# A change to a kernel

A Trainium2 kernel in raw Bass. Each change is traced through the code before it is run; then its result is given, and at the end why.

## The inputs

From the reference program:

~~~python
D_MODEL = 1024
BATCH = 1
SEQ = 1024
DEPTH = 2
GRID_W = 64
D_ATTN = D_MODEL // 2
D_HGRN = D_MODEL // 4
D_CONV = D_MODEL - D_ATTN - D_HGRN
HEAD_DIM = 64
N_HEADS = D_ATTN // HEAD_DIM
N_KV_HEADS = 2
KV_GROUP = N_HEADS // N_KV_HEADS
ROPE_THETA = 10000.0
Q_BLOCK = 128
HGRN_HEAD_DIM = 64
HGRN_HEADS = D_HGRN // HGRN_HEAD_DIM
HGRN_CHUNK = 64
F_MIN = 1e-6
CONV_WIDTH = 31
CONV_PAD = (CONV_WIDTH - 1) // 2
D_FF = ((8 * D_MODEL // 3 + 255) // 256) * 256
EPS = 1e-6
LN_EPS = 1e-5
SPLITS = (D_ATTN, N_KV_HEADS * HEAD_DIM, N_KV_HEADS * HEAD_DIM,
          D_HGRN, D_HGRN, D_HGRN, D_HGRN, D_HGRN, D_CONV, D_CONV)
D_IN_PROJ = int(sum(SPLITS))
SPLIT_IDX = tuple(int(c) for c in np.cumsum(SPLITS)[:-1])
kernel_name = "hybrid_attn_hgrn2_conformer_encoder"
_drawn_inputs = setup_inputs
def setup_inputs(seed: int = 0) -> dict:
    key = jax.random.key(seed)
    ks = jax.random.split(key, 24)
    f32 = jnp.float32
    def gain(k, shape):
        return 1.0 + 0.02 * jax.random.normal(k, shape, f32)
    def bias(k, shape):
        return 0.02 * jax.random.normal(k, shape, f32)
    def dense(k, shape, fan_in):
        return jax.random.normal(k, shape, f32) * fan_in ** -0.5
    return {
        "x": jax.random.normal(ks[0], (BATCH, SEQ, D_MODEL), f32),
        "mix_norm_w": gain(ks[1], (DEPTH, D_MODEL)),
        "w_in": dense(ks[2], (DEPTH, D_MODEL, D_IN_PROJ), D_MODEL),
        "q_norm_w": gain(ks[3], (DEPTH, HEAD_DIM)),
        "k_norm_w": gain(ks[4], (DEPTH, HEAD_DIM)),
        "hgrn_lb_logits": 0.5 * jax.random.normal(ks[5], (DEPTH, 2, D_HGRN), f32),
        "hgrn_gnorm_w": gain(ks[6], (DEPTH, HGRN_HEAD_DIM)),
        "conv_dw_w": dense(ks[7], (DEPTH, CONV_WIDTH, D_CONV), CONV_WIDTH),
        "conv_dw_b": bias(ks[8], (DEPTH, D_CONV)),
        "conv_ln_w": gain(ks[9], (DEPTH, D_CONV)),
        "conv_ln_b": bias(ks[10], (DEPTH, D_CONV)),
        "conv_pw_w": dense(ks[11], (DEPTH, D_CONV, D_CONV), D_CONV),
        "conv_pw_b": bias(ks[12], (DEPTH, D_CONV)),
        "attn_out_norm_w": gain(ks[13], (DEPTH, D_ATTN)),
        "conv_out_norm_w": gain(ks[14], (DEPTH, D_CONV)),
        "w_out": dense(ks[15], (DEPTH, D_MODEL, D_MODEL), D_MODEL),
        "ffn_norm_w": gain(ks[16], (DEPTH, D_MODEL)),
        "w_gate": dense(ks[17], (DEPTH, D_MODEL, D_FF), D_MODEL),
        "w_up": dense(ks[18], (DEPTH, D_MODEL, D_FF), D_MODEL),
        "w_down": dense(ks[19], (DEPTH, D_FF, D_MODEL), D_FF),
    }
def setup_inputs(seed=0):
    import zlib
    import numpy as np
    out = dict(_drawn_inputs(seed))
    spreads = {}
    factors = {'q_norm_w': 4.278,
     'k_norm_w': 4.7,
     'hgrn_gnorm_w': 8.0,
     'conv_ln_w': 4.287,
     'conv_ln_b': 4.122,
     'attn_out_norm_w': 3.235,
     'conv_out_norm_w': 5.447,
     'ffn_norm_w': 3.748,
     'conv_pw_b': 4.9}
    for name, (base, spread) in spreads.items():
        noise = np.random.default_rng([zlib.crc32(name.encode()), seed]).standard_normal(out[name].shape)
        drawn = base * np.exp(spread * noise) if base else spread * noise
        out[name] = __import__('jax').numpy.asarray(drawn.astype(out[name].dtype))
    for name, factor in factors.items():
        out[name] = (out[name] * factor).astype(out[name].dtype)
    return out
~~~

## The kernel

This version passes the check below. Parts that the changes do not touch are left out, as marked.

~~~python
from contextlib import ExitStack
import numpy as np
import concourse.bass as bass
from concourse import mybir
ALU = mybir.AluOpType
ACT = mybir.ActivationFunctionType
AX = mybir.AxisListType
F32 = mybir.dt.float32
F32R = mybir.dt.float32r
U8 = mybir.dt.uint8
U32 = mybir.dt.uint32
BF16 = mybir.dt.bfloat16
P = 128
DEPTH = 2
S = 1024
D = 1024
KT = D // P
HALF = 512
HD = 64
D_ATTN, D_HGRN, D_CONV = 512, 256, 256
# ... lines 21 to 25 left out
D_FF = 2816
FT = D_FF // P
EPS, LN_EPS, F_MIN = 1e-6, 1e-5, 1e-6
C = 128
NC = S // C
# ... lines 31 to 34 left out
IN_ORDER = (18, 16, 19, 17,
# ... lines 36 to 39 left out
JOB_QKV, JOB_GATE, JOB_QV, JOB_G = 4, 10, 14, 18
GROUPS = (8, 8, 6)
N_IN, N_OUT = len(IN_ORDER), D // P
JOBS = N_IN + N_OUT + sum(2 * g + N_OUT for g in GROUPS)
JOB_OUT = N_IN
JOB_FFN = JOB_OUT + N_OUT
W8_PER_LAYER = JOBS - N_OUT
VC = {}
# ... lines 48 to 54 left out
def build(nc, x_in, w8, w6, vecs, lb_in, pw_in, consts, cos_sin_in, masks_in, y):
    with ExitStack() as ctx:
        base = [16512]
        def at(name, offset, shape, dt=F32):
            return nc.alloc_sbuf_tensor_at(name, shape, dt, offset=offset)
        def sb(name, shape, dt=F32, size=4):
            off = base[0]
            n = size
            for d in shape[1:]:
                n *= d
            base[0] += (n + 31) // 32 * 32
            return at(name, off, shape, dt)
        def sem(name):
            return ctx.enter_context(nc.semaphore(name))
        X0 = base[0]
        X = sb("x_res", [P, KT, S])
        H0 = base[0]
        HH = sb("h_hi", [P, KT, S], F32R)
        HL = sb("h_lo", [P, KT, S], F32R)
        WR = sb("w_raw", [P, 2, KT, P])
        WH = sb("w_hi", [P, 2, KT, P], F32R)
        WL = sb("w_lo", [P, 2, KT, P], F32R)
        cst = sb("consts", [P, NCONST])
        vec_all = sb("vec_all", [P, DEPTH, NVEC])
        vec = sb("vec", [P, NVEC])
        pw_all = sb("pw_all", [P, DEPTH, 2 * D_CONV])
        pw = sb("pw", [P, 2, D_CONV])
        masks = sb("masks", [P, 2, 3, C], U8, 1)
        keep = sb("keep", [P, S], BF16, 2)
        lbl = sb("lb_logits", [P, DEPTH, 4])
        lb_all = sb("lb_all", [P, DEPTH, 8])
        lb = sb("lb", [P, 8])
        small = sb("small", [P, 16])
        negmax = sb("negmax", [P, 64])
# ... lines 89 to 94 stand in the diff
        AH = at("act_hi", A0, [P, 8, S], F32R)
        AL = at("act_lo", A0 + 32768, [P, 8, S], F32R)
        T0 = at("tmp0", A0 + 65792, [P, S])
        T1 = at("tmp1", A0 + 65792 + 4096, [P, S])
# ... lines 99 to 106 stand in the diff
        SF = at("gate_b", A0 + 8448, [P, 4, S])
        SN = at("gate_k", A0 + 8448 + 16384, [P, 4, S])
        QV = at("hgrn_qv", A0 + 8448 + 32768, [P, 4, S])
        G = at("hgrn_g", A0 + 8448 + 49152, [P, 2, S])
        QKV = at("qkv", X0, [P, 6, S])
        CA = at("conv_acc", X0 + 24576, [P, 2, S])
        RQ = at("rope_rs", A0, [P, S])
        RT = at("rope_t", A0 + 4096, [P, S])
        RQ2 = at("rope_sq", A0 + 8448 + 49152 + 4096, [P, S])
        CSQ = at("conv_sq", A0, [P, 2, S])
        CR = at("conv_rs", A0 + 65792, [P, S])
        off = H0
        EX, TOK, MS = [], [], []
        for b in range(4):
            EX.append(at(f"ex{b}", off, [P, SLOTS, 2, C])); off += SLOTS * 1024
            TOK.append(at(f"tok{b}", off, [P, 2, 2, C])); off += 2048
            MS.append(at(f"ms{b}", off, [P, 2, 2, C])); off += 2048
        off = H0 + 65536 - 8192
        HO = at("hgrn_o", off, [P, 2, S])
# ... lines 126 to 138 left out
        MIX = [(4 + t, HO[:, t, :]) for t in range(2)] + [(6 + t, CA[:, t, :]) for t in range(2)] + \
              [(t, QKV[:, t, :]) for t in range(4)]
        B01 = ctx.enter_context(nc.psum_tensor("b01", [P, 2, HALF], F32))
        B23 = ctx.enter_context(nc.psum_tensor("b23", [P, 2, HALF], F32))
        B45 = ctx.enter_context(nc.psum_tensor("b45", [P, 2, HALF], F32))
        B67 = ctx.enter_context(nc.psum_tensor("b67", [P, 2, HALF], F32))
        JP = (B01, B23)
        def flat(t):
            return t[:, :, :].rearrange("p a b -> p (a b)")
# ... lines 148 to 150 left out
        s_raw = [sem("w_raw_even"), sem("w_raw_odd")]
        s_whi = sem("w_hi_done")
        s_split = sem("w_split")
        s_job = sem("job_done")
        s_free = [sem("psum_even_free"), sem("psum_odd_free")]
        s_acc = sem("sumsq_ready")
# ... lines 157 to 162 stand in the diff
        s_ah = sem("act_hi_done")
        s_al = sem("act_lo_done")
        s_small = sem("small_ready")
        s_lbe = sem("lb_exp")
        s_passed = sem("waits_passed")
        s_rope = sem("cos_sin_loaded")
# ... lines 169 to 198 left out
        s_ml = sem("mix_lo")
# ... lines 200 to 210 left out
        s_ri = sem("attn_rinv")
        s_pn = sem("attn_p_pool")
        s_pm = sem("attn_p_dve")
        s_pt = sem("attn_pt")
        s_pth = sem("attn_pt_hi")
        s_ptl = sem("attn_pt_lo")
# ... lines 217 to 223 stand in the diff
                    s_oo]
        def tokens(j, b):
            n, d = 2 * j + b // 2, b % 2
            start = n * C if d == 0 else S - C - n * C
            return start, start + C - 1 if d == 0 else start
        def halves(ap, size, d, later):
# ... lines 230 to 234 left out
        def _(sp):
            sp.dma_start(X[:, :, :], x_in).then_inc(s_x, 16)
# ... lines 237 to 239 left out
            for s in counters:
                sp.sem_inc(s, 1)
            def load(src, slot, kt, job):
                sp.wait_ge(s_split, job + 1)
# ... lines 244 to 252 left out
            with sp.Fori(0, DEPTH) as l:
                stream(l, N_IN, 0, l * W8_PER_LAYER, w8)
                stream(l, 2, JOB_OUT, l * W8_PER_LAYER + JOB_OUT, w8)
                sp.wait_ge(s_ml, (l + 1) * 8 + 1)
                sp.wait_ge(s_xst, l * 128 + 16)
                sp.dma_start(X[:, :, :], y).then_inc(s_x, 16)
                stream(l, W8_PER_LAYER - JOB_OUT - 2, JOB_OUT + 2, l * W8_PER_LAYER + JOB_OUT + 2, w8)
                stream(l, N_OUT, W8_PER_LAYER, l * N_OUT, w6)
            sp.wait_ge(s_split, DEPTH * JOBS + 1)
            sp.dma_start(WR[:, 0, :, :], w8[0].rearrange("p (k c) -> p k c", k=KT)).then_inc(s_raw[0], 16)
            sp.wait_ge(s_xst, 16 + DEPTH * 128)
            sp.wait_ge(s_split, DEPTH * JOBS + 3)
        @block.gpsimd
        def _(pool):
            pool.memset(small[:, 8:9], 0.0).then_inc(s_split, 1)
            pool.memset(small[:, 9:10], 0.0).then_inc(s_split, 1)
            def split(slot, job):
                pool.wait_ge(s_whi, job + 2)
# ... lines 271 to 282 stand in the diff
                def exponents(j, b):
                    start, last = tokens(j, b)
                    d = b % 2
                    f = SF[:, 2 * d:2 * d + 2, bass.ds(start, C)]
                    blocks = f.rearrange("p t (n q) -> p t n q", q=LEAF)
                    mid = LEAF // 2 - 1 + d
                    pool.tensor_tensor(EX[b][:, K_LEAF, :, :].rearrange("p t (n q) -> p t n q", q=LEAF),
                                       blocks[:, :, :, mid:mid + 1].to_broadcast([P, 2, C // LEAF, LEAF]), blocks,
                                       ALU.subtract)
                    pool.tensor_tensor(EX[b][:, K_END, :, :],
                                       SF[:, 2 * d:2 * d + 2, bass.ds(last, 1)].to_broadcast([P, 2, C]), f,
                                       ALU.subtract).then_inc(s_pd, 1)
                def keys(j, b):
                    start, _ = tokens(j, b)
                    d, tok = b % 2, bass.ds(start, C)
                    k = SN[:, 2 * d:2 * d + 2, tok]
                    pool.wait_ge(s_he, l * STEPS + 4 * j + b + 2)
                    pool.sem_inc(s_passed, 1)
# ... lines 301 to 311 left out
                def step(j, b, ahead):
                    if b + 3 < ahead:
                        pool.wait_ge(s_ho, l * STEPS + 4 * j + b + 1)
                        pool.sem_inc(s_passed, 1)
# ... lines 316 to 318 left out
                with pool.Fori(0, STEPS // 4 - 1) as j:
# ... lines 320 to 323 left out
                for u in range(16):
                    n = u * 4
                    pool.wait_ge(s_ri, l * 64 + n + 2)
                    pool.sem_inc(s_passed, 1)
                    pool.tensor_scalar(PB[:, u % 2, 0, :], PB[:, u % 2, 0, :], rinv[:, n:n + 1], None,
                                       ALU.mult).then_inc(s_pn, 1)
# ... lines 330 to 344 stand in the diff
        @block.scalar
        def _(act):
            def round_hi(slot, job, count, done):
                act.wait_ge(s_raw[slot], count)
                act.wait_ge(s_job, done + 1)
                act.copy(WH[:, slot, :, :], WR[:, slot, :, :]).then_inc(s_whi, 1)
            round_hi(0, 0, 16, 0)
            def next_hi(par, pair, job):
                act.wait_ge(s_job, job + 1)
                if par == 0:
                    act.wait_ge(s_raw[1], (pair + 1) * 16)
                    act.copy(WH[:, 1, :, :], WR[:, 1, :, :]).then_inc(s_whi, 1)
# ... lines 357 to 364 stand in the diff
                        act.wait_ge(s_job, job + 2)
# ... lines 366 to 372 stand in the diff
            def residual_square(l, done, first, store):
                def evac(j, par, ps):
                    i = done + 2 * j + par
                    tile = X[:, bass.ds(2 * j + par, 1), :].rearrange("p o s -> p (o s)")
                    act.wait_ge(s_free[par], l * (JOBS // 2) + first // 2 + j + 2)
                    act.wait_ge(s_acc, i + 1)
                    act.activation(SQ[:, :], tile, ACT.Square).then_inc(s_sq, 1)
                    if store:
                        act.dma_start(y[:, bass.ds(2 * j + par, 1), :].rearrange("p o s -> p (o s)"),
# ... lines 382 to 384 left out
            act.dma_start(y, X[:, :, :]).then_inc(s_xst, 16)
            act.wait_ge(s_small, 2)
            for k in range(KT):
                if k > 0:
                    act.wait_ge(s_acc, k + 1)
                act.activation(SQ[:, :], X[:, k, :], ACT.Square).then_inc(s_sq, 1)
# ... lines 391 to 402 stand in the diff
                job_pairs(l, JOB_QKV, JOB_GATE - JOB_QKV, to_qkv, to_qkv)
                def rope_square(t):
                    act.wait_ge(s_rst, l * 5 + t + 1)
                    act.activation(RQ2[:, :], QKV[:, t, :], ACT.Square).then_inc(s_rsq, 1)
                def rope_root(t):
                    act.wait_ge(s_rst, l * 5 + t + 2)
                    act.wait_ge(s_rn, l * 5 + t + 1)
                    act.activation(RQ[:, :], flat(B45), ACT.Sqrt, bias=small[:, 2:3] if t < 4 else small[:, 1:2],
                                   scale=1.0 if t < 4 else 1.0 / HD).then_inc(s_rrt, 1)
                for job in range(JOB_GATE, N_IN):
                    par = job % 2
                    next_hi(par, l * (JOBS // 2) + job // 2, l * JOBS + job)
                    if job == JOB_GATE + 1:
                        act.wait_ge(s_dw, (l + 1) * 2 * CONV_WIDTH + 1)
                    if JOB_GATE < job <= JOB_GATE + 5:
                        rope_root(job - JOB_GATE - 1)
# ... lines 419 to 424 left out
                    if job == 17:
                        act.wait_ge(s_ct, l * 4 + 3)
                        act.activation(CR[:, :], flat(B45), ACT.Sqrt, bias=small[:, 3:4],
                                       scale=1.0 / D_CONV).then_inc(s_ca, 1)
                        act.wait_ge(s_gf, l + 2)
                        act.activation(SF[:, :, :], SF[:, :, :], ACT.Ln).then_inc(s_gl, 1)
                    if job == 18:
                        act.wait_ge(s_cv, l * 3 + 3)
                        for t in range(2):
                            ins = act.activation(CA[:, t, :], CA[:, t, :], ACT.Silu,
                                                 bias=vec[:, VC["lnb"] + t:VC["lnb"] + t + 1])
                        ins.then_inc(s_ca, 1)
                    if job == 19:
                        act.wait_ge(s_ct, l * 4 + 4)
                        for t, ps in ((0, B45), (1, B67)):
                            bias = vec[:, VC["pwb"] + t:VC["pwb"] + t + 1]
# ... lines 441 to 443 left out
                    act.wait_ge(s_job, l * JOBS + job + 2)
                    ps = flat(JP[par])
                    if job < JOB_QV:
                        act.activation(SF[:, job - JOB_GATE, :], ps, ACT.Sigmoid)
                        act.activation(SN[:, job - JOB_GATE, :], ps, ACT.Sigmoid, scale=-1.0).then_inc(s_free[par], 1)
                    elif job < JOB_G:
                        act.copy(QV[:, job - JOB_QV, :], ps).then_inc(s_free[par], 1)
                    else:
                        act.activation(G[:, par, :], ps, ACT.Silu).then_inc(s_free[par], 1)
                act.wait_ge(s_ct, l * 4 + 4 + 1)
                act.activation(CR[:, :], flat(B45), ACT.Sqrt, bias=small[:, 1:2],
                               scale=1.0 / D_CONV).then_inc(s_ca, 1)
                act.drain()
# ... lines 457 to 486 left out
                act.drain()
# ... lines 488 to 490 left out
                for t, ps in ((0, B45), (1, B67)):
                    act.wait_ge(s_tp, tp + 1 + t + 1)
                    act.activation(NR[:, t, :], flat(ps), ACT.Sqrt, bias=small[:, 1:2],
                                   scale=1.0 / HD).then_inc(s_ta, 1)
                act.drain()
                for g in range(N_KV):
                    act.copy(KHH[64 * g:64 * g + 64, g, :], QKV[64 * g:64 * g + 64, 4, :]).then_inc(s_kq, 1)
                act.drain()
# ... lines 499 to 507 left out
                def q_hi(u):
                    t, par, h = u // 4, (u // 2) % 2, u % 2
                    if u >= 2:
                        act.wait_ge(s_as, l * 64 + (u - 1) * 4 + 1)
                    r = slice(64 * par, 64 * par + 64)
                    act.copy(QS[r, u % 2, :], QKV[r, t, h * HALF:(h + 1) * HALF]).then_inc(s_qh, 1)
                def o_low(u):
                    act.wait_ge(s_pv, l * 128 + (u + 1) * 8 + 1)
                    if u >= 1:
                        act.wait_ge(s_oo, l * 16 + u + 1)
# ... lines 518 to 523 stand in the diff
                        if v >= 0:
                            for kt in (2 * m, 2 * m + 1):
                                n = v * 8 + kt
                                act.wait_ge(s_pt, l * 128 + n + 2)
                                if n >= 2:
                                    act.wait_ge(s_pv, l * 128 + n)
                                act.copy(PTH[:, kt % 2, :], B45[:, kt % 2, :]).then_inc(s_pth, 1)
                        if u < 16:
# ... lines 532 to 535 left out
                            act.activation(PB[:, u % 2, m, :], flat(JP[m % 2]), ACT.Exp, bias=negmax[:, n:n + 1],
# ... lines 537 to 542 left out
                act.drain()
                act.wait_ge(s_oo, l * 16 + 16 + 1)
                act.activation(SQT[:, :, :], QKV[:, 0:4, :], ACT.Square).then_inc(s_ta, 1)
                for n, (k, src) in enumerate(MIX):
                    if n == 4:
                        act.wait_ge(s_tp, tp + 4)
                        act.activation(NR[:, 0, :], flat(B45), ACT.Sqrt, bias=small[:, 1:2],
                                       scale=1.0 / D_ATTN).then_inc(s_ta, 1)
                    if n >= 4:
                        act.wait_ge(s_mf, l * 4 + n - 2)
                    elif n == 0:
                        act.wait_ge(s_tv, tv + 2)
# ... lines 555 to 575 stand in the diff
                    if gi == len(GROUPS) - 1:
                        update = residual_square(l, 16 + l * 16, first, True)
                        job_pairs(l, first, N_OUT, update, update)
                    else:
                        job_pairs(l, first, N_OUT, nothing, nothing)
                    first += N_OUT
        @block.vector
        def _(dve):
            SUB, MUL, ADD = ALU.subtract, ALU.mult, ALU.add
            def mul(out, a, b):
                return dve.tensor_tensor(out, a, b, MUL)
            dve.memset(small[:, 1:2], EPS)
            dve.memset(small[:, 2:3], EPS * HD)
            dve.memset(small[:, 3:4], LN_EPS)
            dve.memset(small[:, 4:5], 0.0)
            dve.memset(ACC[:, :], 0.0)
            dve.drain()
            dve.memset(small[:, 7:8], 0.0).then_inc(s_small, 1)
            def add_square(i):
                dve.drain()
                dve.wait_ge(s_sq, i + 2)
                dve.tensor_tensor(ACC[:, :], ACC[:, :], SQ[:, :], ADD).then_inc(s_acc, 1)
# ... lines 598 to 605 left out
            dve.drain()
            for i in range(DEPTH):
                dve.tensor_tensor(ll[:, i, :], ll[:, i, :], small[:, 12:16], SUB)
            dve.drain()
            dve.memset(keep[:, ::C], 0.0)
            dve.tensor_copy(small[:, 8:9], ll[:, 0, 0:1]).then_inc(s_small, 1)
            dve.wait_ge(s_lbe, 2)
            dve.tensor_tensor(small[:, 12:16], ll[:, 0, :], ll[:, 1, :], ADD)
            dve.drain()
            dve.reciprocal(small[:, 12:16], small[:, 12:16])
            dve.drain()
            for i in range(DEPTH):
                mul(ll[:, i, :], ll[:, i, :], small[:, 12:16])
            dve.drain()
            dve.tensor_tensor(la[:, 0, 0:4], ll[:, 0, :], ll[:, 0, :], SUB)
            dve.tensor_tensor(la[:, 1, 0:4], ll[:, 0, :], ll[:, 1, :], ADD)
            dve.drain()
            dve.tensor_tensor(la[:, 1, 0:4], la[:, 1, 0:4], ll[:, 0, :], SUB)
            dve.drain()
            for i in range(DEPTH):
                dve.tensor_scalar(la[:, i, 4:8], la[:, i, 0:4], -1.0, 1.0, MUL, ADD)
            dve.drain()
            def col(name, k=0):
# ... lines 629 to 647 stand in the diff
                        if evac:
                            dve.wait_ge(s_job, l * JOBS + first + 2 * j + par + 2)
                            evac(j, par, flat(JP[par]))
            def residual(l, done, stat):
                def evac(j, par, ps):
                    tile = X[:, bass.ds(2 * j + par, 1), :].rearrange("p o s -> p (o s)")
                    dve.tensor_tensor(tile, ps, tile, ADD).then_inc(s_free[par], 1)
# ... lines 655 to 657 left out
            with dve.Fori(0, DEPTH) as l:
                dve.wait_ge(s_job, l * JOBS + 1)
                dve.tensor_copy(vec[:, :], vec_all[:, bass.ds(l, 1), :].rearrange("p o n -> p (o n)"))
                dve.tensor_copy(pw[:, :, :].rearrange("p k n -> p (k n)"),
                                pw_all[:, bass.ds(l, 1), :].rearrange("p o n -> p (o n)"))
                dve.tensor_copy(lb[:, :], lb_all[:, bass.ds(l, 1), :].rearrange("p o n -> p (o n)"))
                dve.drain()
# ... lines 665 to 670 stand in the diff
                    dve.memset(U[:, t, PAD + S:PAD + S + PAD], 0.0)
                def glu(j, par, ps):
                    dve.wait_ge(s_free[0], l * (JOBS // 2) + j + 2)
                    u = U[:, bass.ds(j, 1), PAD:PAD + S].rearrange("p o s -> p (o s)")
                    dve.tensor_tensor(u, ps, u, MUL).then_inc(s_free[1], 1)
                job_pairs(l, 0, JOB_QKV, None, glu)
                dve.wait_ge(s_xst, 16 + l * 128)
                dve.sem_inc(s_passed, 1)
                dve.drain()
                for w in range(CONV_WIDTH):
                    for t in range(2):
                        n = 2 * w + t
                        dve.wait_ge(s_dw, l * (2 * CONV_WIDTH) + max(n - 1, 0) + 1)
                        win, tap = U[:, t, w:w + S], col("dww", t * CONV_WIDTH + w)
                        if w == 0:
                            ins = dve.tensor_scalar(CA[:, t, :], win, tap, col("dwb", t), MUL, ADD)
# ... lines 687 to 689 left out
                def rope(t):
# ... lines 691 to 693 left out
                    dve.drain()
                    dve.scalar_tensor_tensor(src, src, col("qn" if t < 4 else "kn"), RQ[:, :], MUL, MUL).then_inc(s_rn, 1)
# ... lines 696 to 698 left out
                    dve.drain()
                    dve.tensor_tensor(src, src, RT[:, :], ADD).then_inc(s_rd, 1)
                dve.drain()
# ... lines 702 to 704 left out
                for par in range(2):
                    dve.wait_ge(s_free[par], l * (JOBS // 2) + JOB_QV // 2 + 1)
# ... lines 707 to 709 left out
                dve.drain()
# ... lines 711 to 718 left out
                dve.drain()
# ... lines 720 to 726 left out
                dve.drain()
                dve.memset(small[:, 7:8], 0.0).then_inc(s_gb, 1)
                dve.wait_ge(s_job, l * JOBS + N_IN + 1)
# ... lines 730 to 733 left out
                def exponents(j, b):
                    start, _ = tokens(j, b)
# ... lines 736 to 750 left out
                def queries(j, b):
                    start, _ = tokens(j, b)
# ... lines 753 to 765 left out
                dve.drain()
# ... lines 767 to 771 left out
                def step(j, b, ahead):
                    d, k = b % 2, l * STEPS + 4 * j + b
                    dve.wait_ge(s_rc, k + 2)
                    for n, (ps, m, part) in enumerate(((B23, 1, 0), (B23, 2, 1), (B45, 0, 0))):
# ... lines 776 to 778 left out
                        dve.sem_inc(s_passed, 1)
                        dve.copy_predicated(
                            MS[b][:, :, :, :], masks[:, d, m, :].unsqueeze(1).unsqueeze(1).to_broadcast([P, 2, 2, C]),
                            ps[:, :, 2 * part * C:2 * (part + 1) * C].rearrange("p a (t c) -> p a t c", t=2)).then_inc(s_cp, 1)
                    if b + 3 < ahead:
                        dve.wait_ge(s_ho, k + 1)
                        dve.sem_inc(s_passed, 1)
                        exponents(j + (b + 3) // 4, (b + 3) % 4)
                    tok = bass.ds(tokens(j, b)[0], C)
                    dve.drain()
                    dve.wait_ge(s_ho, k + 2)
                    dve.sem_inc(s_passed, 1)
# ... lines 791 to 806 left out
                dve.drain()
# ... lines 808 to 810 left out
                dve.drain()
                dve.scalar_tensor_tensor(HO[:, :, :], HO[:, :, :], col("hgn"), NR[:, :, :], MUL, MUL)
                dve.drain()
                mul(HO[:, :, :], HO[:, :, :], G[:, :, :]).then_inc(s_tv, 1)
                dve.drain()
                dve.wait_ge(s_kq, l * 2 + 3)
                for g in range(N_KV):
                    r = slice(64 * g, 64 * g + 64)
                    dve.tensor_tensor(KLL[r, g, :], QKV[r, 4, :], KHH[r, g, :].bitcast(F32), SUB).then_inc(s_kl2, 1)
                dve.wait_ge(s_vh, l + 2)
                dve.tensor_tensor(VST[:, :, :, 1, :], B67[:, :, :].rearrange("p a (b g e) -> p (a b) g e", g=N_KV, e=HD),
                                  VST[:, :, :, 0, :].bitcast(F32), SUB).then_inc(s_vl, 1)
                def q_lo(u):
# ... lines 824 to 826 left out
                    dve.tensor_tensor(QS[o, u % 2, :], QKV[r, t, h * HALF:(h + 1) * HALF],
                                      QS[r, u % 2, :].bitcast(F32), SUB).then_inc(s_ql2, 1)
# ... lines 829 to 833 left out
                def normalise(n):
                    dve.wait_ge(s_ex, l * 64 + n + 2)
                    dve.reciprocal(rinv[:, n:n + 1], rowsum[:, n:n + 1]).then_inc(s_ri, 1)
                    if n % 4:
                        dve.wait_ge(s_ri, l * 64 + n + 2)
                        block_n = PB[:, (n // 4) % 2, n % 4, :]
                        dve.tensor_scalar(block_n, block_n, rinv[:, n:n + 1], None, MUL).then_inc(s_pm, 1)
                q_lo(0)
                q_lo(1)
                for u in range(17):
# ... lines 844 to 846 left out
                    for m in range(4):
                        if u < 16:
                            n = u * 4 + m
                            dve.wait_ge(s_as, l * 64 + n + 2)
                            dve.tensor_reduce(negmax[:, n:n + 1], flat(JP[m % 2]), AX.X, ALU.max, negate=True).then_inc(s_mx, 1)
                        if u < 16 and m > 0:
                            normalise(4 * u + m - 1)
                        if v >= 0:
                            for kt in (2 * m, 2 * m + 1):
                                dve.wait_ge(s_pth, l * 128 + v * 8 + kt + 2)
                                dve.tensor_tensor(PTL[:, kt % 2, :], B45[:, kt % 2, :],
                                                  PTH[:, kt % 2, :].bitcast(F32), SUB).then_inc(s_ptl, 1)
# ... lines 859 to 863 left out
                dve.drain()
                def mixed_lo(n):
                    k, src = MIX[n]
                    dve.wait_ge(s_mh, l * 8 + n + 2)
                    dve.tensor_tensor(HL[:, k, :], src, HH[:, k, :].bitcast(F32), SUB).then_inc(s_ml, 1)
                for n in range(4):
                    mixed_lo(n)
                    if n == 1:
                        dve.drain()
                dve.wait_ge(s_ta, ta + 5 + 1)
                dve.reciprocal(NR[:, 0, :], NR[:, 0, :])
                dve.drain()
                for n in range(4, 8):
                    src = MIX[n][1]
                    dve.scalar_tensor_tensor(src, src, col("attn", n - 4), NR[:, 0, :], MUL, MUL).then_inc(s_mf, 1)
# ... lines 879 to 881 left out
                dve.drain()
                dve.memset(ACC[:, :], 0.0)
                dve.wait_ge(s_x, 16 * (l + 2))
                dve.sem_inc(s_passed, 1)
                update = residual(l, 8 + l * 16, True)
                job_pairs(l, JOB_OUT, N_OUT, update, update)
                dve.drain()
                norm_h(l, 1, "ffn")
                first, pairs = JOB_FFN, 0
                for gi, g in enumerate(GROUPS):
                    def product(j, par, ps):
                        n = l * FT + pairs + j
                        dve.wait_ge(s_free[0], l * (JOBS // 2) + first // 2 + j + 2)
                        dve.wait_ge(s_al, n + 1)
                        mul(T1[:, :], ps, T0[:, :]).then_inc(s_free[1], 1)
                    job_pairs(l, first, 2 * g, None, product)
                    first += 2 * g
                    pairs += g
                    stat = gi == len(GROUPS) - 1
                    if stat:
                        dve.wait_ge(s_al, l * FT + pairs + 1)
                        dve.memset(ACC[:, :], 0.0)
                    update = residual(l, 16 + l * 16, stat)
                    job_pairs(l, first, N_OUT, update, update)
                    dve.drain()
# ... lines 907 to 946 stand in the diff
                        pe.wait_ge(s_rd, l * 5 + t)
                        full(B67, rot, QKV[:, t - 1, :]).then_inc(s_rr, 1)
                    if t < 5:
                        pe.wait_ge(s_rsq, l * 5 + t + 2)
                        if t:
                            pe.wait_ge(s_rrt, l * 5 + t + 1)
                        full(B45, head_ones, RQ2[:, :]).then_inc(s_rst, 1)
                    if job == 15:
                        pe.wait_ge(s_dw, (l + 1) * 2 * CONV_WIDTH + 1)
                        pe.wait_ge(s_rrt, l * 5 + 5 + 1)
                        full(B45, ones, CA[:, 0, :], True, False)
                        full(B45, ones, CA[:, 1, :], False, True).then_inc(s_ct, 1)
                    if job == 16:
                        pe.wait_ge(s_ca, l * 5 + 2)
                        full(B45, ones, CSQ[:, 0, :], True, False)
                        full(B45, ones, CSQ[:, 1, :], False, True).then_inc(s_ct, 1)
# ... lines 963 to 968 left out
                    if job == 19:
                        pe.wait_ge(s_ca, l * 5 + 4 + 1)
                        full(B45, ones, CSQ[:, 0, :], True, False)
                        full(B45, ones, CSQ[:, 1, :], False, True).then_inc(s_ct, 1)
                for par in range(2):
                    pe.wait_ge(s_free[par], l * (JOBS // 2) + N_IN // 2 + 1)
                    pe.sem_inc(s_passed, 1)
# ... lines 976 to 983 left out
                def begin(j, b):
# ... lines 985 to 993 left out
                    scores(B01, 1, b, RECT + 1, RECT + 1).then_inc(s_sc, 1)
                pe.wait_ge(s_ca, l * 5 + 5 + 1)
                begin(0, 0)
                def step(j, b, ahead):
# ... lines 998 to 1001 left out
                    scores(B45, 0, b, K_LEAF, Q_LEAF).then_inc(s_sc, 1)
# ... lines 1003 to 1026 left out
                full(B45, head_ones, SQT[:, 0, :]).then_inc(s_tp, 1)
# ... lines 1028 to 1047 left out
                for u in range(18):
                    v = u - 1
                    for m in range(4):
# ... lines 1051 to 1061 left out
                        if 0 <= v < 16:
                            for kt in (2 * m, 2 * m + 1):
# ... lines 1064 to 1069 left out
                                for z in range(4):
                                    ins = pe.transpose(B45[:, kt % 2, z * P:(z + 1) * P],
                                                       PB[:, v % 2, z, kt * P:(kt + 1) * P], ident)
# ... lines 1073 to 1076 left out
                        if m > 0 and 0 <= v < 16:
                            pv(v, 2 * m - 2)
                            pv(v, 2 * m - 1)
                pe.wait_ge(s_ta, ta + 4 + 1)
                for t in range(4):
                    ins = full(B45, ones, SQT[:, t, :], t == 0, t == 3)
# ... lines 1083 to 1095 stand in the diff
    f = np.float32
    rows = S // GRID_W
    row = np.repeat(np.arange(rows, dtype=f), GRID_W)
    colm = np.tile(np.arange(GRID_W, dtype=f), rows)
    half = HD // 2
    inv = (f(ROPE_THETA) ** (-np.arange(0, half, 2, dtype=f) / f(half))).astype(f)
# ... lines 1102 to 1111 left out
    ones = np.ones((P, P), f)
# ... lines 1113 to 1118 left out
    for d in range(2):
        first, later = (s, t) if d == 0 else (t, s)
# ... lines 1121 to 1125 left out
def kernel(**inputs):
# ... lines 1127 to 1134 left out
    for l in range(DEPTH):
# ... lines 1136 to 1138 left out
        for g in GROUPS:
            pair = np.stack([gate[t0:t0 + g], up[t0:t0 + g]], axis=1).reshape(2 * g, P, KT * P)
# ... lines 1141 to 1171 left out
~~~

## The check

Each version is built for the chip and then run in the instruction-level simulator with its race detector on. The run must end, and the outputs must be finite and agree with the reference within bounds. A version can fail by a data race, a semaphore race, a deadlock, NaN or inf, wrong values, a read of memory that it has not written, or a refusal by the build. The simulator fills memory that was never written with NaN and refuses most reads of bytes that still belong to an earlier tile.

## Change 1, to the kernel above

~~~diff
--- before.py
+++ after.py
@@ -89,6 +89,7 @@
         rowsum = sb("rowsum", [P, 64])
         rinv = sb("rinv", [P, 64])
         state = sb("state", [P, 4, P])
+        tok_stat = sb("tok_stat", [P, 32])
         dec = sb("dec", [P, 4, 2])
         rot, ones, head_ones, ident = (cst[:, i * P:(i + 1) * P] for i in range(4))
         A0 = base[0]
@@ -99,8 +100,7 @@
         cos_sin = at("cos_sin", A0 + 65792, [P, 2, S])
         cos, sin = cos_sin[:, 0, :], cos_sin[:, 1, :]
         SQ, ACC = T0, T1
-        RS = at("rs", A0, [P, S])
-        HT = at("h_tmp", A0 + 4096, [P, 3, S])
+        HT = at("h_tmp", A0, [P, 3, S])
         mask_f32 = at("mask_f32", A0, [P, 2, 3, C])
         UW = 1056
         U = at("conv_u", A0, [P, 2, UW])
@@ -157,6 +157,9 @@
         s_sq = sem("square_done")
         s_stat = sem("norm_stat")
         s_root = sem("norm_root")
+        s_rec = sem("norm_reciprocal")
+        s_bc = sem("norm_broadcast")
+        s_hlp = sem("h_lo_done_pool")
         s_ht = sem("h_f32")
         s_hh = sem("h_hi_done")
         s_hl = sem("h_lo_done")
@@ -217,7 +220,7 @@
         s_pv = sem("attn_pv")
         s_ot = sem("attn_o_lo")
         s_oo = sem("attn_o_done")
-        counters = [s_whi, s_job, *s_free, s_acc, s_sq, s_stat, s_root, s_ht, s_hh, s_hl, s_ah, s_al, s_small, s_lbe,
+        counters = [s_whi, s_job, *s_free, s_acc, s_sq, s_stat, s_root, s_rec, s_bc, s_hlp, s_ht, s_hh, s_hl, s_ah, s_al, s_small, s_lbe,
                     s_rsq, s_rst, s_rrt, s_rn, s_rr, s_rd, s_dw, s_gf, s_gl, s_gb, s_hd, s_pd, s_he, s_qm, s_km, s_tr,
                     s_tok, s_sc, s_rc, s_cp, s_ho, s_st, s_ca, s_cv, s_ct, s_ta, s_tv, s_tp, s_mf, s_mh, s_ml, s_kq, s_kl2, s_kd,
                     s_vt, s_vh, s_vl, s_qh, s_ql2, s_as, s_mx, s_ex, s_ri, s_pn, s_pm, s_pt, s_pth, s_ptl, s_pv, s_ot,
@@ -271,12 +274,21 @@
                 pool.tensor_tensor(WL[:, slot, :, :], WR[:, slot, :, :], WH[:, slot, :, :].bitcast(F32),
                                    ALU.subtract).then_inc(s_split, 1)
             split(0, 0)
+            def norm_lo(l, n):
+                first = l * JOBS + (JOB_FFN if n else 0)
+                split(1, first + 1)
+                for k in range(1, KT, 2):
+                    pool.wait_ge(s_hh, l * 16 + n * 8 + k + 2)
+                    pool.tensor_tensor(HL[:, k, :], HT[:, k % 3, :], HH[:, k, :].bitcast(F32),
+                                       ALU.subtract).then_inc(s_hlp, 1)
+                split(0, first + 2)
             def splits(l, first_job, jobs):
                 with pool.Fori(0, jobs // 2) as j:
                     split(1, l * JOBS + first_job + 2 * j + 1)
                     split(0, l * JOBS + first_job + 2 * j + 2)
             with pool.Fori(0, DEPTH) as l:
-                splits(l, 0, N_IN)
+                norm_lo(l, 0)
+                splits(l, 2, N_IN - 2)
                 pool.wait_ge(s_gb, l + 2)
                 pool.wait_ge(s_job, l * JOBS + N_IN + 1)
                 pool.sem_inc(s_passed, 1)
@@ -330,15 +342,22 @@
                 splits(l, JOB_OUT, N_OUT)
                 first = JOB_FFN
                 pairs = 0
+                def product_lo(j):
+                    pool.wait_ge(s_ah, l * FT + pairs + j + 2)
+                    pool.tensor_tensor(AL[:, bass.ds(j, 1), :].rearrange("p o s -> p (o s)"), T1[:, :],
+                                       AH[:, bass.ds(j, 1), :].rearrange("p o s -> p (o s)").bitcast(F32),
+                                       ALU.subtract).then_inc(s_al, 1)
                 for gi, g in enumerate(GROUPS):
-                    with pool.Fori(0, g) as j:
+                    begun = 1 if gi == 0 else 0
+                    if begun:
+                        norm_lo(l, 1)
+                        product_lo(0)
+                    with pool.Fori(0, g - begun) as i:
+                        j = i + begun
                         job = l * JOBS + first + 2 * j
                         split(1, job + 1)
                         split(0, job + 2)
-                        pool.wait_ge(s_ah, l * FT + pairs + j + 2)
-                        pool.tensor_tensor(AL[:, bass.ds(j, 1), :].rearrange("p o s -> p (o s)"), T1[:, :],
-                                           AH[:, bass.ds(j, 1), :].rearrange("p o s -> p (o s)").bitcast(F32),
-                                           ALU.subtract).then_inc(s_al, 1)
+                        product_lo(j)
                     splits(l, first + 2 * g, N_OUT)
                     first += 2 * g + N_OUT
                     pairs += g
@@ -357,8 +376,16 @@
                 else:
                     act.wait_ge(s_raw[0], (pair + 2) * 16)
                     act.copy(WH[:, 0, :, :], WR[:, 0, :, :]).then_inc(s_whi, 1)
-            def job_pairs(l, first, count, even, odd):
-                with act.Fori(0, count // 2) as j:
+            def job_pairs(l, first, count, even, odd, begun=0):
+                if begun:
+                    job = l * JOBS + first
+                    act.wait_ge(s_job, job + 2)
+                    even(0, 0, flat(JP[0]))
+                    next_hi(1, l * (JOBS // 2) + first // 2, job + 1)
+                    act.wait_ge(s_job, job + 3)
+                    odd(0, 1, flat(JP[1]))
+                with act.Fori(0, count // 2 - begun) as i:
+                    j = i + begun
                     for par, evac in ((0, even), (1, odd)):
                         job = l * JOBS + first + 2 * j + par
                         next_hi(par, l * (JOBS // 2) + first // 2 + j, job)
@@ -366,7 +393,8 @@
                         evac(j, par, flat(JP[par]))
             def norm_hi(l, n):
                 act.wait_ge(s_stat, l * 2 + n + 2)
-                act.activation(RS[:, :], flat(B45), ACT.Sqrt, bias=small[:, 1:2], scale=1.0 / D).then_inc(s_root, 1)
+                act.activation(tok_stat[:, 0:NC], B45[:, 0, 0:NC], ACT.Sqrt, bias=small[:, 1:2],
+                               scale=1.0 / D).then_inc(s_root, 1)
                 for k in range(KT):
                     act.wait_ge(s_ht, l * 16 + n * 8 + k + 2)
                     act.copy(HH[:, k, :], HT[:, k % 3, :]).then_inc(s_hh, 1)
@@ -391,12 +419,13 @@
             act.wait_ge(s_small, 3)
             act.activation(lbl[:, :, :], lbl[:, :, :], ACT.Exp).then_inc(s_lbe, 1)
             with act.Fori(0, DEPTH) as l:
+                next_hi(0, l * (JOBS // 2), l * JOBS)
                 norm_hi(l, 0)
                 act.dma_start(cos_sin[:, :, :], cos_sin_in).then_inc(s_rope, 16)
                 def glu_gate(j, par, ps):
                     act.activation(U[:, bass.ds(j, 1), PAD:PAD + S].rearrange("p o s -> p (o s)"), ps,
                                    ACT.Sigmoid).then_inc(s_free[0], 1)
-                job_pairs(l, 0, JOB_QKV, glu_gate, lambda j, par, ps: None)
+                job_pairs(l, 0, JOB_QKV, glu_gate, lambda j, par, ps: None, 1)
                 def to_qkv(j, par, ps):
                     act.copy(QKV[:, bass.ds(2 * j + par, 1), :].rearrange("p o s -> p (o s)"), ps).then_inc(s_free[par], 1)
                 act.wait_ge(s_xst, 16 + l * 128)
@@ -518,6 +547,7 @@
                     act.copy(OT[:, :], B67[64:128, u % 2, :]).then_inc(s_ot, 1)
                 q_hi(0)
                 q_hi(1)
+                next_hi(0, l * (JOBS // 2) + JOB_OUT // 2, l * JOBS + JOB_OUT)
                 for u in range(17):
                     v = u - 1
                     for m in range(4):
@@ -555,21 +585,18 @@
                         act.wait_ge(s_cv, l * 3 + 4)
                     act.copy(HH[:, k, :], src).then_inc(s_mh, 1)
                 update = residual_square(l, 8 + l * 16, JOB_OUT, False)
-                job_pairs(l, JOB_OUT, N_OUT, update, update)
+                job_pairs(l, JOB_OUT, N_OUT, update, update, 1)
+                next_hi(0, l * (JOBS // 2) + JOB_FFN // 2, l * JOBS + JOB_FFN)
                 norm_hi(l, 1)
                 first, pairs = JOB_FFN, 0
                 for gi, g in enumerate(GROUPS):
-                    with act.Fori(0, g) as j:
-                        job = l * JOBS + first + 2 * j
-                        pair = l * (JOBS // 2) + first // 2 + j
-                        next_hi(0, pair, job)
-                        act.wait_ge(s_job, job + 2)
-                        act.wait_ge(s_free[1], pair + 1)
-                        act.activation(T0[:, :], flat(B01), ACT.Silu).then_inc(s_free[0], 1)
-                        next_hi(1, pair, job + 1)
-                        act.wait_ge(s_free[1], pair + 2)
-                        act.wait_ge(s_job, job + 3)
+                    def silu(j, par, ps):
+                        act.wait_ge(s_free[1], l * (JOBS // 2) + first // 2 + j + 1)
+                        act.activation(T0[:, :], ps, ACT.Silu).then_inc(s_free[0], 1)
+                    def product_hi(j, par, ps):
+                        act.wait_ge(s_free[1], l * (JOBS // 2) + first // 2 + j + 2)
                         act.copy(AH[:, bass.ds(j, 1), :].rearrange("p o s -> p (o s)"), T1[:, :]).then_inc(s_ah, 1)
+                    job_pairs(l, first, 2 * g, silu, product_hi, 1 if gi == 0 else 0)
                     first += 2 * g
                     pairs += g
                     nothing = lambda j, par, ps: None
@@ -629,19 +656,23 @@
                 return vec[:, VC[name] + k:VC[name] + k + 1]
             def norm_h(l, n, name):
                 dve.wait_ge(s_root, l * 2 + n + 2)
-                dve.reciprocal(RS[:, :], RS[:, :])
-                dve.drain()
+                dve.reciprocal(tok_stat[:, NC:2 * NC], tok_stat[:, 0:NC]).then_inc(s_rec, 1)
+                dve.wait_ge(s_bc, l * 2 + n + 2)
                 def scaled(k):
                     if k >= 3:
-                        dve.wait_ge(s_hl, l * 16 + n * 8 + k - 1)
-                    dve.scalar_tensor_tensor(HT[:, k % 3, :], X[:, k, :], col(name, k), RS[:, :], MUL,
+                        if k % 2:
+                            dve.wait_ge(s_hl, l * 8 + n * 4 + (k - 3) // 2 + 2)
+                        else:
+                            dve.wait_ge(s_hlp, l * 8 + n * 4 + (k - 3) // 2 + 2)
+                    dve.scalar_tensor_tensor(HT[:, k % 3, :], X[:, k, :], col(name, k), flat(B45), MUL,
                                              MUL).then_inc(s_ht, 1)
                 scaled(0)
                 for k in range(KT):
                     if k + 1 < KT:
                         scaled(k + 1)
-                    dve.wait_ge(s_hh, l * 16 + n * 8 + k + 2)
-                    dve.tensor_tensor(HL[:, k, :], HT[:, k % 3, :], HH[:, k, :].bitcast(F32), SUB).then_inc(s_hl, 1)
+                    if k % 2 == 0:
+                        dve.wait_ge(s_hh, l * 16 + n * 8 + k + 2)
+                        dve.tensor_tensor(HL[:, k, :], HT[:, k % 3, :], HH[:, k, :].bitcast(F32), SUB).then_inc(s_hl, 1)
             def job_pairs(l, first, count, even, odd):
                 with dve.Fori(0, count // 2) as j:
                     for par, evac in ((0, even), (1, odd)):
@@ -665,6 +696,8 @@
                 norm_h(l, 0, "mix")
                 dve.drain()
                 dve.wait_ge(s_hh, l * 16 + 8 + 1)
+                dve.sem_inc(s_passed, 1)
+                dve.wait_ge(s_hlp, l * 8 + 4 + 1)
                 dve.sem_inc(s_passed, 1)
                 for t in range(2):
                     dve.memset(U[:, t, 0:PAD], 0.0)
@@ -907,40 +940,64 @@
                     first += N_OUT
         @block.tensor
         def _(pe):
-            def norm_stat(count, sem_out):
-                pe.wait_ge(s_acc, count + 1)
-                for h in range(2):
-                    ins = pe.matmul(B45[:, h, :], ones, ACC[:, h * HALF:(h + 1) * HALF], start=True, stop=True)
-                ins.then_inc(sem_out, 1)
-            def product(ps, par, xh, xl, order, ready=None):
+            def broadcast(ps, columns):
+                for c, values in enumerate(columns):
+                    ins = pe.matmul(ps[:, c // 4, c % 4 * P:(c % 4 + 1) * P], values, ident, start=True, stop=True)
+                return ins
+            def norm_stat(l, n):
+                pe.wait_ge(s_acc, l * 16 + n * 8 + 8 + 1)
+                for c in range(NC):
+                    ins = pe.matmul(B45[:, 0, c:c + 1], ACC[:, c * C:(c + 1) * C], ones[:, 0:1], start=True, stop=True)
+                ins.then_inc(s_stat, 1)
+                pe.wait_ge(s_rec, l * 2 + n + 2)
+                broadcast(B45, [tok_stat[:, NC + c:NC + c + 1].to_broadcast([P, P]) for c in range(NC)]).then_inc(s_bc, 1)
+            def tiles(ps, par, xh, xl, order, ready=None, begin=True, end=True):
                 for n, k in enumerate(order):
                     if ready:
-                        pe.wait_ge(ready[0], ready[1] + n + 2)
+                        ready(k)
                     for z, (w, x) in enumerate(((WL, xh), (WH, xl), (WH, xh))):
                         for h in range(2):
                             ins = pe.matmul(ps[:, h, :], w[:, par, k, :], x[:, k, h * HALF:(h + 1) * HALF],
-                                            start=(n == 0 and z == 0), stop=(n == len(order) - 1 and z == 2))
-                ins.then_inc(s_job, 1)
-            def jobs(l, first, count, xh, xl, order, s_k, k0):
+                                            start=(begin and n == 0 and z == 0),
+                                            stop=(end and n == len(order) - 1 and z == 2))
+                if end:
+                    ins.then_inc(s_job, 1)
+            def first_pair(l, first, order, ready):
+                for par in range(2):
+                    pe.wait_ge(s_split, l * JOBS + first + par + 3)
+                    pe.wait_ge(s_free[par], l * (JOBS // 2) + first // 2 + 1)
+                for k in order[:4]:
+                    tiles(JP[0], 0, HH, HL, [k], ready, k == order[0], False)
+                    tiles(JP[1], 1, HH, HL, [k], None, k == order[0], False)
+                tiles(JP[0], 0, HH, HL, order[4:], ready, False, True)
+                tiles(JP[1], 1, HH, HL, order[4:], None, False, True)
+            def jobs(l, first, count, xh, xl, order, ready=None):
                 with pe.Fori(0, count // 2) as j:
                     for par in range(2):
                         pe.wait_ge(s_split, l * JOBS + first + 2 * j + par + 3)
                         pe.wait_ge(s_free[par], l * (JOBS // 2) + first // 2 + j + 1)
-                        product(JP[par], par, xh, xl, order, None if par else (s_k, k0))
+                        tiles(JP[par], par, xh, xl, order, None if par else ready)
             def full(ps, lhsT, tile, start=True, stop=True):
                 for h in range(2):
                     ins = pe.matmul(ps[:, h, :], lhsT, tile[:, h * HALF:(h + 1) * HALF], start=start, stop=stop)
                 return ins
             pe.wait_ge(s_const, 16 * 5)
             with pe.Fori(0, DEPTH) as l:
-                norm_stat(8 + l * 16, s_stat)
+                norm_stat(l, 0)
                 order = list(range(KT))
-                jobs(l, 0, JOB_QKV, HH, HL, order, s_hl, l * 16)
-                jobs(l, JOB_QKV, JOB_GATE - JOB_QKV, HH, HL, order, s_hl, l * 16)
+                def h_ready(n):
+                    def ready(k):
+                        if k % 2:
+                            pe.wait_ge(s_hlp, l * 8 + n * 4 + k // 2 + 2)
+                        else:
+                            pe.wait_ge(s_hl, l * 8 + n * 4 + k // 2 + 2)
+                    return ready
+                first_pair(l, 0, order, h_ready(0))
+                jobs(l, 2, JOB_GATE - 2, HH, HL, order)
                 for job in range(JOB_GATE, N_IN):
                     pe.wait_ge(s_split, l * JOBS + job + 3)
                     pe.wait_ge(s_free[job % 2], l * (JOBS // 2) + job // 2 + 1)
-                    product(JP[job % 2], job % 2, HH, HL, order)
+                    tiles(JP[job % 2], job % 2, HH, HL, order)
                     t = job - JOB_GATE
                     if 1 <= t <= 5:
                         pe.wait_ge(s_rn, l * 5 + t + 1)
@@ -1083,13 +1140,21 @@
                 ins.then_inc(s_tp, 1)
                 pe.wait_ge(s_ex, (l + 1) * 64 + 1)
                 pe.sem_inc(s_passed, 1)
-                jobs(l, JOB_OUT, N_OUT, HH, HL, [k for k, _ in MIX], s_ml, l * 8)
-                norm_stat(16 + l * 16, s_stat)
+                def mix_ready(k):
+                    pe.wait_ge(s_ml, l * 8 + [t for t, _ in MIX].index(k) + 2)
+                first_pair(l, JOB_OUT, [k for k, _ in MIX], mix_ready)
+                jobs(l, JOB_OUT + 2, N_OUT - 2, HH, HL, order)
+                norm_stat(l, 1)
                 first, pairs = JOB_FFN, 0
-                for g in GROUPS:
-                    jobs(l, first, 2 * g, HH, HL, order, s_hl, l * 16 + 8)
+                for gi, g in enumerate(GROUPS):
+                    begun = 1 if gi == 0 else 0
+                    if begun:
+                        first_pair(l, first, order, h_ready(1))
+                    jobs(l, first + 2 * begun, 2 * (g - begun), HH, HL, order)
                     first += 2 * g
-                    jobs(l, first, N_OUT, AH, AL, list(range(g)), s_al, l * FT + pairs)
+                    def act_ready(k):
+                        pe.wait_ge(s_al, l * FT + pairs + k + 2)
+                    jobs(l, first, N_OUT, AH, AL, list(range(g)), act_ready)
                     first += N_OUT
                     pairs += g
 def _tables():
~~~

### Trace

1. The hunks, in order.
   - `tok_stat` [P,32] is added after `state`. `RS` goes and `HT` moves to A0.
   - `s_rec`, `s_bc` and `s_hlp` are added and listed in `counters`.
   - Pool: `norm_lo` does odd-k `HL`; `splits` now starts at job 2; FFN trip 0 is peeled; `product_lo` is added.
   - ACT: `job_pairs` gains `begun`; the root goes to `tok_stat`; three early `next_hi` calls are added; the FFN loop is rewritten.
   - DVE: `norm_h` keeps even-k `HL`, reads `flat(B45)` and uses new counts. A `s_hlp` wait is added before the `U` memsets.
   - PE: `broadcast`, `norm_stat`, `tiles`, `first_pair` and `jobs`, with new `ready` functions.

2. Space. `tok_stat` costs 128 B.
   - 16512 + 3·32768 + 3·8192 = 139392.
   - Constants at 512 columns add 2048. `vec_all` and `vec`, at about 95 columns by the visible names, add 1152. `pw_all`, `pw`, `masks` and `keep` add 4096+2048+768+2048. The small tiles, `state`, `tok_stat` and `dec` add 192+768+2048+128+32. A0 is near 154720.
   - The printed end is A0+65792+8192 = 228704, against 224 KiB = 229376, about 670 B free. `NCONST` and `NVEC` are in lines left out, so this total is an estimate.

3. Norm arithmetic. `matmul(B45[:, 0, c:c+1], ACC chunk, ones[:, 0:1])` gives out[m] = sum over k of ACC[k, 128c+m], so token m of chunk c lies on partition m. The Trainium skill's tensor engine page gives the product as `lhsT.T @ rhs`. With the column broadcast as lhsT and `ident` as rhs, out[m,n] = v[n] on every partition. Chunk c goes to bank c//4, columns (c%4)·128, which in `flat(B45)` is token 128c+n. The value is right.

4. Do eight `start=True` matmuls in one bank destroy each other? The skill's PSUM page says that only the bits of the bank are cleared, not the data, and that packed groups which accumulate nothing are fine. Columns are disjoint and nothing accumulates. `scalar_tensor_tensor` has one PSUM tensor input, which the same page permits for VectorE.

5. Order on `B45` and `tok_stat`.
   - PE s_stat → ACT reads B45 and writes columns 0–7, s_root → DVE reciprocal into 8–15, s_rec → PE overwrites B45, s_bc → DVE `scaled`. Each wait is l·2+n+2 on a counter starting at 1: 2, 3, then 4, 5.
   - Next PE write to B45 in layer l: the rope `full(B45, head_ones, ...)`. PE has by then passed `h_ready(7)`, which needs Pool's k=7, which needs s_hh, which needs s_ht of `scaled(7)`. After n=1 the same holds before the next layer's statistics. Ordered.

6. Norm loop. HT slot k%3.
   - k=3 waits s_hl ≥ base+2, which is `HL[0]`. That instruction stands before `scaled(3)` in DVE order (k=0 body, then `scaled(3)` in the k=2 body), so no self-deadlock.
   - k=4 waits s_hlp ≥ base+2, which is Pool's k=1; Pool waits s_hh base+3, two ACT copies (k=0, 1), whose HT tiles are already issued.
   - k=5 waits base+3 for `HL[2]`; k=6 waits base+3 for Pool's k=3; k=7 waits base+4 for `HL[4]`.
   - Each lo subtraction follows the ACT copy of the same slot, so both readers are covered.
   - Increments per layer: four of each per norm, so base l·8+n·4+1 matches. PE `h_ready`: k=7 waits base+4, the fourth.

7. HT at A0. `U` covers A0..+8448 and HT A0..+12288.
   - DVE pads wait s_hh l·16+9, and s_hlp l·8+5 after all four Pool reads. `glu_gate(0)` writes U after job 0 completes, and job 0 waited for all eight k.
   - In the FFN, `AH[0..2]` lies exactly on HT; `product_hi(0)` runs after both first jobs, so after all HT reads.
   - `mask_f32` lay under `RS`, which ACT wrote before s_root; DVE writes HT after that same s_root, so whatever ordered the old write orders this one. `AH` reads of the previous layer end before PE's s_stat.

8. Weight slots. Is any job's hi or lo lost or doubled?
   - Pool in-layer: `norm_lo` 1, 2; `splits(l, 2, N_IN-2)` 3..20; `splits(JOB_OUT, 8)` 21..28; `norm_lo` 29, 30; loop j=1 gives 31, 32. Sequential as before.
   - ACT: `next_hi(0)` makes job first+1 early; the peeled pair then calls only `next_hi(1)`, making first+2. The Fori starts at j=1 with its own `next_hi(0)`, making first+3. Sequential.

9. Does `first_pair` deadlock? It waits for s_split of first+1, i.e. value first+4.
   - Mix: Pool's `split(1, 1)` needs s_whi 3, given by the `next_hi` ahead of `norm_hi`. SP loads job 1 at s_split ≥ 2, given by the two memsets.
   - JOB_OUT: ACT's early call waits s_job for job 19 and raw load 21; the two-job `stream` stands before SP's s_ml wait. Pool's split comes after its attention loop, which needs nothing from JOB_OUT.
   - FFN: job 29 is loaded once split 27 is done; `splits(JOB_OUT, 8)` has done that.
   - `split(0, first+2)` waits for job `first` to finish, after Pool's own four HL tiles, so no circle.

10. Is `WH[:, 1]` overwritten early before attention? `next_hi` waits until job 19, the last reader of slot 1, is done, and that job had waited for its split. The peeled `next_hi(1)` writes slot 0 after s_job of the first job; the second job reads slot 1 only. Aliases placed in left-out lines cannot be seen.

11. Accumulation. `start` is set only for k == order[0], z == 0, per bank; `JP[0]` and `JP[1]` are different banks, so interleaving clears nothing foreign. The last z of order[4:] ends each group; s_job rises for job 0, then job 1. The second job's tiles use `None`, but each k was already waited for on the same queue. `s_free` for both pars is awaited first.

12. MIX: index of k in 4,5,6,7,0,1,2,3 gives l·8+n+2, as before. The following `jobs` needs no wait, all k having passed. FFN `silu` and `product_hi` keep the pair+1 and pair+2 waits on s_free[1]; `first` and `pairs` are read before they advance. Pool's `HL[k]` write for n=1 follows s_hh, after PE's JOB_OUT reads by way of s_stat. `HL` and `HT` are SBUF, so legal for GpSimd.

13. Weighing. No fault was met. The riskiest new access is DVE reading `flat(B45)` through the whole norm while PE starts on the first pair; it closes by `pe.wait_ge(s_hlp, ...)` in `h_ready` before any later B45 write. Residual doubt: the SBUF total, and a stride-0 fp32 stationary operand, on which the Trainium skill does not say. The forecast is a pass.

Verdict before the run: it passes the check (chance of passing: 86 in 100).

### Result

The version passed the check.

## Why change 1 passed

A near version read memory that it had not written, or went out of bounds:

~~~text
RuntimeError: Attempt to read data for sbuf tensor h_tmp_77 (id: 34) accessed memory that's potentially conflicting with
  - conv_u_79 (line 59, 
~~~

From that version to this one:

~~~diff
--- before.py
+++ after.py
@@ -698,4 +698,6 @@
                 dve.wait_ge(s_hh, l * 16 + 8 + 1)
                 dve.sem_inc(s_passed, 1)
+                dve.wait_ge(s_hlp, l * 8 + 4 + 1)
+                dve.sem_inc(s_passed, 1)
                 for t in range(2):
                     dve.memset(U[:, t, 0:PAD], 0.0)
~~~

`HT` and `U` both start at A0. `HT` has three 4096-byte slots and `U` covers 8448 bytes, so the zero pads that DVE writes into `U` land on `HT` bytes. Before the change, every `HL` subtraction of the norm read `HT` on DVE itself. `dve.drain()` and the `s_hh` wait, which covers ACT's copies, were then enough.

The change gives k = 1, 3, 5, 7 to Pool. At the end of the norm, slot 1 holds k = 7 and slot 2 holds k = 5, and Pool reads both. `s_hh` at l·16+9 shows only that ACT has copied the tiles. Pool itself waits for that count before it reads k = 7, so nothing held the memsets behind Pool.

`dve.wait_ge(s_hlp, l * 8 + 4 + 1)` supplies the order. The counter starts at 1 and gets eight increments per layer, so 5 in layer 0 and 13 in layer 1 mean that all four mix tiles have been read.

The near version lacks only this wait and the `sem_inc` after it. Its message says that a read of `h_tmp_77` meets bytes conflicting with `conv_u_79`. The message as printed names no instruction, but ACT's copies are behind the `s_hh` wait and DVE's own reads come earlier in its program order, so the reader is Pool's subtraction. The deciding rule, that a read of bytes taken over by another tile is refused, is the checker's. The overlap and the missing order come from the code.

The trace in hindsight. The forecast was right. Step 7 decided it: it quotes the overlap of `U` with `HT` and requires "s_hlp l·8+5 after all four Pool reads", which is exactly the line that the near version lacks. Step 13 ranks a different access, the `B45` read, as the riskiest.

Step 6 uses "base" in two senses. Its waits in `scaled` count from l·8+n·4, while "k=7 waits base+4, the fourth" counts from the l·8+n·4+1 named just before it. The code's `k // 2 + 2` = 5 is that base+4, the fourth increment above the starting 1, so the count itself is right.

Step 2 rested on `NCONST` and `NVEC`, which are in left-out lines. The pass settles that the layout fits and that the build and simulator accept the broadcast stationary operand. It does not show what a chip does with that operand (not run).

To carry over. When part of a loop's reads of a scratch tile moves to another engine, check each later write to memory aliasing that tile: a wait on the old readers, or an explicit drain of the old engine, no longer covers a read by the new engine that the old engine had not waited for.
